# A change to a kernel

A Trainium2 kernel in raw Bass. Each change is traced through the code before it is run; then its result is given, and at the end why.

## The inputs

From the reference program:

~~~python
D_MODEL = 1024
BATCH = 1
SEQ = 256
DEPTH = 1
SSM_WIDTH = D_MODEL // 2
SSM_GROUP = 16
SSM_GROUPS = SSM_WIDTH // SSM_GROUP
SSM_STATE = 64
DT_MIN = 1e-3
DT_MAX = 1e-1
ATTN_HEADS = 8
HEAD_DIM = 64
ATTN_WIDTH = ATTN_HEADS * HEAD_DIM
MOBA_BLOCK = 256
MOBA_TOPK = 3
Q_CHUNK = 64
ROPE_THETA = 500000.0
ROT_DIM = HEAD_DIM // 4
IN_WIDTH = SSM_WIDTH + 3 * ATTN_WIDTH + 2 * D_MODEL
N_EXPERTS = 32
TOP_K = 4
D_FF = D_MODEL
SWIGLU_LIMIT = 7.0
SWIGLU_ALPHA = 1.702
EXPERT_ROWS = 256
RMS_EPS = 1e-5
kernel_name = 'hybrid_s5_moba_moe_block'
_drawn_inputs = setup_inputs
def setup_inputs(seed: int = 0) -> dict:
    key = jax.random.key(seed)
    ks = jax.random.split(key, 32)
    f32 = jnp.float32
    L, D, G, P, C = DEPTH, D_MODEL, SSM_GROUPS, SSM_STATE, SSM_GROUP
    def nrm(k, shape, scale):
        return jax.random.normal(k, shape, f32) * scale
    u01 = jax.random.uniform(ks[8], (L, G), f32)
    return {
        'x': nrm(ks[0], (BATCH, SEQ, D), 1.0),
        'c': nrm(ks[1], (BATCH, D), 1.0),
        'w_ada': nrm(ks[2], (L, D, 6 * D), D ** -0.5),
        'b_ada': nrm(ks[3], (L, 6 * D), 0.01),
        'g_mix': 1.0 + nrm(ks[4], (L, D), 0.01),
        'w_in': nrm(ks[5], (L, D, IN_WIDTH), D ** -0.5),
        'ssm_a_re': -0.5 + nrm(ks[6], (L, G, P), 0.01),
        'ssm_a_im': math.pi * jnp.arange(P, dtype=f32) + nrm(ks[7], (L, G, P), 0.01),
        'ssm_log_dt': math.log(DT_MIN) + u01 * (math.log(DT_MAX) - math.log(DT_MIN)),
        'ssm_b_re': nrm(ks[9], (L, G, P, C), (2 * C) ** -0.5),
        'ssm_b_im': nrm(ks[10], (L, G, P, C), (2 * C) ** -0.5),
        'ssm_c_re': nrm(ks[11], (L, G, C, P), (2 * P) ** -0.5),
        'ssm_c_im': nrm(ks[12], (L, G, C, P), (2 * P) ** -0.5),
        'ssm_d': nrm(ks[13], (L, SSM_WIDTH), 1.0),
        'w_glu': nrm(ks[14], (L, SSM_WIDTH, 2 * D), SSM_WIDTH ** -0.5),
        'w_attn_o': nrm(ks[15], (L, ATTN_WIDTH, D), ATTN_WIDTH ** -0.5),
        'w_out': nrm(ks[16], (L, D, D), D ** -0.5),
        'g_ffn': 1.0 + nrm(ks[17], (L, D), 0.01),
        'w_router': nrm(ks[18], (L, D, N_EXPERTS), D ** -0.5),
        'b_router': nrm(ks[19], (L, N_EXPERTS), 0.01),
        'w_gu': nrm(ks[20], (L, N_EXPERTS, D, 2 * D_FF), D ** -0.5),
        'b_gu': nrm(ks[21], (L, N_EXPERTS, 2 * D_FF), 0.01),
        'w_down': nrm(ks[22], (L, N_EXPERTS, D_FF, D), D_FF ** -0.5),
        'b_down': nrm(ks[23], (L, N_EXPERTS, D), 0.01),
        'g_final': 1.0 + nrm(ks[24], (D,), 0.01),
    }
def setup_inputs(seed=0):
    import zlib
    import numpy as np
    out = dict(_drawn_inputs(seed))
    spreads = {}
    factors = {'g_mix': 6.193,
     'ssm_a_re': 64.0,
     'ssm_log_dt': 20.947,
     'ssm_b_re': 22.472,
     'ssm_b_im': 32.195,
     'ssm_c_re': 25.152,
     'ssm_c_im': 22.018,
     'b_gu': 40.565,
     'b_down': 56.534,
     'g_final': 33.396,
     'ssm_a_im': 5.989,
     'g_ffn': 6.719,
     'b_router': 6.316}
    for name, (base, spread) in spreads.items():
        noise = np.random.default_rng([zlib.crc32(name.encode()), seed]).standard_normal(out[name].shape)
        drawn = base * np.exp(spread * noise) if base else spread * noise
        out[name] = jnp.asarray(drawn.astype(out[name].dtype))
    for name, factor in factors.items():
        out[name] = (out[name] * factor).astype(out[name].dtype)
    return out
~~~

## The kernel

This version passes the check below. Parts that the changes do not touch are left out, as marked.

~~~python
from contextlib import ExitStack
import numpy as np
import concourse.bass as bass
from concourse import mybir
F32 = mybir.dt.float32
I32 = mybir.dt.int32
ALU = mybir.AluOpType
ACT = mybir.ActivationFunctionType
AX = mybir.AxisListType
P = 128
D = 1024
T = 256
TT = T // P
KD = D // P
W = D // 2
KW = W // P
HEADS, HD = 8, 64
G, N, C = 32, 64, 16
ST = G * N // P
EXPERTS, TOPK = 32, 4
CAP = 64
OVER = 15
ITEMS = EXPERTS + OVER
COLS = ITEMS + 1
SLOTS = 12
SLOT = 2048
EPS = 1e-5
LIMIT, ALPHA = 7.0, 1.702
THETA = 500000.0
HALF = HD // 8
TWO_PI = 2.0 * np.pi
ROUND = 1.5 * 2.0 ** 23
C_TRI, C_SLOT, C_TRI32, C_ID32, C_Q, C_E, C_MB, C_SL = 0, 128, 192, 224, 256, 272, 273, 275
C_COS, C_SIN, C_CAUSAL = 280, 312, 344
C_ALL = 472
C_BIAS = 280
BF16 = mybir.dt.bfloat16
R_C, R_GMIX, R_D, R_ADA, R_WIDE, R_GFFN, R_ALL = 0, 8, 16, 20, 36, 68, 76
RUN = 4
H_COLS, H_SSM, H_ALL = P, P + R_ALL, 2 * P
SH1, SC1, GT1, SH2, SC2, GT2 = (8 * j for j in range(6))
def constants():
    c = np.zeros((P, C_ALL), np.float32)
    p = np.arange(P)
    inv = (1.0 / THETA ** (np.arange(0, 2 * HALF, 2, dtype=np.float32) / (2 * HALF))).astype(np.float32)
    ang = (np.arange(TT, dtype=np.float32)[None, :, None] * P + p.astype(np.float32)[:, None, None]) * inv[np.arange(2 * HALF) % HALF]
    c[:, C_COS:C_COS + 2 * HALF * TT] = np.cos(ang).reshape(P, -1)
    c[:, C_SIN:C_SIN + 2 * HALF * TT] = (np.sin(ang) * np.repeat([-1.0, 1.0], HALF)).reshape(P, -1)
    c[:, C_TRI:C_TRI + P] = p[:, None] < p[None, :]
    past = np.where(p[None, :] <= p[:, None], 0.0, -1e30)
    c[:, C_CAUSAL:C_CAUSAL + P] = past
    c[:, C_SLOT:C_SLOT + CAP] = np.arange(1, CAP + 1)
    e = np.arange(EXPERTS)
    c[:EXPERTS, C_TRI32:C_TRI32 + EXPERTS] = e[:, None] <= e[None, :]
    c[:, C_ID32:C_ID32 + EXPERTS] = (p % EXPERTS)[:, None] == e[None, :]
    c[:, C_SL] = p % CAP + 1
    c[:, C_Q:C_Q + OVER + 1] = np.arange(OVER + 1)
    c[:EXPERTS, C_E] = e
    c[:, C_MB:C_MB + 2] = (p // N)[:, None] == np.arange(2)
    return c
def head_layout(c, g_mix, ssm_d, b_ada, g_ffn, a_re, a_im, log_dt):
    head = np.zeros((P, H_ALL), np.float32)
    head[:, 0:P] = np.eye(P)
    cols = head[:, H_COLS:H_COLS + R_ALL]
    for at, v in ((R_C, c[0]), (R_GMIX, g_mix[0]), (R_D, ssm_d[0]), (R_ADA, b_ada[0, 0:2 * D])):
        cols[:, at:at + v.shape[0] // P] = v.reshape(-1, P).T
    wide = np.concatenate([b_ada[0, 2 * D:6 * D], g_ffn[0]]).reshape(-1, P, RUN)
    cols[:, R_WIDE:R_ALL] = wide.transpose(1, 0, 2).reshape(P, -1)
    for j, v in enumerate((a_re[0], a_im[0], np.repeat(log_dt[0], N))):
        head[:, H_SSM + ST * j:H_SSM + ST * j + ST] = v.reshape(ST, P).T
    return head
def first_layout(w_ada):
    w = w_ada[0, :, 0:2 * D].reshape(KD // 2, 2, P, 2, 2, RUN, P)
    return np.ascontiguousarray(w.transpose(4, 0, 2, 1, 5, 3, 6).reshape(KD, P, SLOT))
def b_layout(b_re, b_im):
    return np.concatenate([b[0].reshape(ST, 2, N, C).transpose(1, 2, 0, 3).reshape(P, ST * C) for b in (b_re, b_im)], axis=1)
def c_layout(c_re, c_im):
    out = np.zeros((2, N, 2, KW, 4, 2, C), np.float32)
    for r, w in enumerate((c_re, c_im)):
        w = w[0].reshape(KW, 4, 2, C, N)
        for q in range(2):
            out[q, :, r, :, :, q, :] = w[:, :, q].transpose(3, 0, 1, 2)
    return out.reshape(P, 2 * KW * P)
def build(nc, x, w_ada, w_in, w_glu, w_attn_o, w_out, w_router, b_router, w_gu, b_gu, w_down, b_down, g_final,
          const, head_in, first_in, b_laid, c_laid, out):
    ctx = ExitStack()
    def sb(name, shape, dt=F32):
        return ctx.enter_context(nc.sbuf_tensor(name, shape, dt))
    def sem(name):
        return ctx.enter_context(nc.semaphore(name))
# ... lines 91 to 93 left out
    hT = sb("hT", [P, KD, T])
    cst = sb("cst", [P, C_BIAS + D])
    ones = sb("ones", [P, P])
    mod = sb("mod", [P, 6 * KD])
    scale1 = sb("scale1", [P, KD])
    scale2 = sb("scale2", [P, KD])
    cond = sb("cond", [P, KD])
    condb = sb("condb", [P, KD, 32])
    stat = sb("stat", [P, 4, TT])
    head = sb("head", [P, H_ALL])
    ident, cols = head[:, 0:P], head[:, H_COLS:H_COLS + R_ALL]
# ... lines 105 to 118 left out
    BT = cut(2 * KW * P).rearrange("p (r m n) -> p r m n", r=2, m=KW)
    CT = cut(2 * KW * P).rearrange("p (r m n) -> p r m n", r=2, m=KW)
# ... lines 121 to 123 left out
    gbT = cut(KD * T).rearrange("p (m t) -> p m t", m=KD)
    z = cut(4 * 512).rearrange("p (b r n) -> p b r n", b=2, r=2)
    gates = z.rearrange("p b r n -> p (b r n)")
    gate_mix, gate_ffn = gates[:, 0:D], gates[:, D:D + D // 2]
    tmp = sb("tmp", [P, 2, 512])
    ptmp = sb("ptmp", [P, 512])
    first_row = [gbT.rearrange("p m t -> p (m t)")[:, 1536 + 256 * half:1792 + 256 * half] for half in range(2)]
    gluT = ecos.rearrange("p s t -> p (s t)")[:, 0:KW * T].rearrange("p (m t) -> p m t", m=KW)
    yaT = ecos.rearrange("p s t -> p (s t)")[:, 1024:3072].rearrange("p (m t) -> p m t", m=KD)
    sigb = ecos.rearrange("p s t -> p (s t)")[:, 3072:4096].rearrange("p (m t) -> p m t", m=KW)
# ... lines 134 to 138 left out
    mx = sb("mx", [P, 2, 8])
    identb, maskb = (condb[:, :, :].rearrange("p k n -> p (k n)").bitcast(BF16)[:, P * j:P * j + P] for j in range(2))
    def xT_bank(k):
        return ps[:, (2, 2, 3, 3, 4, 4, 7, 7)[k], (k % 2) * T:(k % 2) * T + T]
    def x2T_bank(i, k):
        b, n = ((0, k) if k < 4 else (1, k - 4)) if i == 0 else ((4, k) if k < 4 else (1 - k // 6, k % 2))
        return ps[:, b, P * n:P * n + P]
    def wide_order(ap):
        return ap.rearrange("p (a n b) -> p a b n", b=RUN, n=P)
    def down_pair(ap, g):
        return ap.rearrange("p (n q) -> p q n", q=4)[:, 2 * g:2 * g + 2, :]
    def rows_of(ap):
        return ap.rearrange("p (q n) -> p q n", q=2)
    def odd_last(ap):
        return ap.rearrange("p (m b) -> p b m", b=RUN)
# ... lines 154 to 162 left out
    def state(j):
        return sprm[:, j, :] if j < 5 else work[:, j - 5, :]
# ... lines 165 to 200 left out
    ps = ctx.enter_context(nc.psum_tensor("ps", [P, 8, 512], F32))
# ... lines 202 to 205 left out
    w_used = sem("w_used")
# ... lines 207 to 209 left out
    names = """x_in const_in head_in late_in gfin_in out_stored ones_set cond_set sprm_sb Bblk_set
# ... lines 211 to 215 left out
        act_set y_sb pw_up pw_sb pwT_set actT_up actT_sb comb_up comb_add sq3 fin_out
        curve_set angle_set pick_half hg_half up_c gate_s xh_set xr_set xm_set rstd_set
        x_split scale1_set turn turned row_max sqsum2 lnD lnA lnP
        cond_half ada_used Bsum_set mask_set phase_hi scale2_set hgl_up hgl_sb sums_set""".split()
    S = {n: sem(n) for n in names}
    def linker(eng, s):
        count = [0]
        def link(ins):
            count[0] += 1
            ins.then_inc(s, 1)
            eng.wait_ge(s, count[0])
        return link
    def square(eng, link, n, own):
        a, b = ecos[:, own, n // 2:n // 2 + 1], esin[:, own, n // 2:n // 2 + 1]
        c1, s1 = ecos[:, own, n + 1:n + 2], esin[:, own, n + 1:n + 2]
        link(eng.tensor_tensor(c1, a, a, ALU.mult))
        link(eng.tensor_tensor(s1, b, b, ALU.mult))
        link(eng.tensor_tensor(ecos[:, own, n:n + 1], c1, s1, ALU.subtract))
        link(eng.tensor_tensor(c1, a, b, ALU.mult))
        link(eng.tensor_tensor(esin[:, own, n:n + 1], c1, c1, ALU.add))
    def double(eng, link, n, own, scratch):
        w = min(ST // 2, 512 // n)
        for s in range(own.start, own.stop, w):
            shape = [P, w, n - 1]
            cn, sn = (e[:, s:s + w, n:n + 1].to_broadcast(shape) for e in (ecos, esin))
            ct, st = ecos[:, s:s + w, 1:n], esin[:, s:s + w, 1:n]
            t0, t1 = (scratch[r][:, 0:w * (n - 1)].rearrange("p (s t) -> p s t", s=w) for r in range(2))
            link(eng.tensor_tensor(t0, ct, cn, ALU.mult))
            link(eng.tensor_tensor(t1, st, sn, ALU.mult))
            link(eng.tensor_tensor(ecos[:, s:s + w, n + 1:2 * n], t0, t1, ALU.subtract))
            link(eng.tensor_tensor(t0, ct, sn, ALU.mult))
            link(eng.tensor_tensor(t1, st, cn, ALU.mult))
            link(eng.tensor_tensor(esin[:, s:s + w, n + 1:2 * n], t0, t1, ALU.add))
    LOW, HIGH = slice(0, ST // 2), slice(ST // 2, ST)
    def first_phase(eng, link, own):
        link(eng.memset(ecos[:, own, 0:1], 1.0))
        link(eng.memset(esin[:, own, 0:1], 0.0))
        link(eng.tensor_copy(ecos[:, own, 1:2], sprm[:, 1, own].unsqueeze(2)))
        link(eng.tensor_copy(esin[:, own, 1:2], sprm[:, 2, own].unsqueeze(2)))
    def kp(w):
        return w.rearrange("(k p) n -> p k n", p=P)
    ada, win, glu, wao, wo = kp(w_ada[0]), kp(w_in[0]), kp(w_glu[0]), kp(w_attn_o[0]), kp(w_out[0])
    def several(kind, *numbers):
        return [(kind, n) for n in numbers]
    order = several("first", 0, 1, 2, 3) + several("in", 0, 2) + several("first", 4, 5, 6, 7) + several("in", 1, *range(3, 15))
    order += several("ada", 0, 1, 2) + several("in", 15) + several("ada", 3, 4, 5) + several("ao", 0, 1) + several("ada", 6, 7)
    order += several("glu", 0, 1) + several("ada", 8, 9, 10) + several("glu", 2, 3) + several("ada", *range(11, 16)) + several("out", 0, 1, 2, 3)
    place = {o: n for n, o in enumerate(order)}
    PRE = len(order)
    use_order = several("first", 0, 1, 2, 3) + several("in", 0) + several("first", 4, 5, 6, 7) + several("in", 2, 1, *range(3, 16))
    use_order += several("ao", 0, 1) + several("glu", 0, 1, 2, 3) + several("out", 0, 1, 2, 3)
    done = {o: n + 1 for n, o in enumerate(use_order)}
    USED = len(use_order)
    def source(kind, n):
        if kind == "first":
            return first_in[n].rearrange("p (k n) -> p k n", k=2)
        if kind == "ada":
            return ada[:, n % KD:n % KD + 1, 2 * D * (1 + n // KD):2 * D * (2 + n // KD)]
        if kind == "in":
            return win[:, 4 * (n % 2):4 * (n % 2) + 4, W * (n // 2):W * (n // 2) + W]
        if kind == "ao":
            return wao[:, :, W * n:W * n + W]
        if kind == "glu":
            j = (0, 2, 1, 3)[n]
            return glu[:, :, W * j:W * j + W]
        return wo[:, 2 * n:2 * n + 2, :]
    PROJ_BANK = (0, 2, 0, 2, 0, 0, 0, 4)
    TURN_BANK = (2, 0)
    MOD_BANK = {1: 6, 2: 2}
    LAST_BANK = (6, 0)
    GU_PIECES, DN_PIECES = 4, 2
    PASS = GU_PIECES + DN_PIECES
    FINE, AHEAD, HALF_AHEAD, COARSE = 5, 6, 10, 28
    FINE_GU = 16 * 4
    WARM = (12, 5, 5, 2)
    EARLY = 4
# ... lines 292 to 303 left out
    def slot(n, k):
        return held(n).rearrange("p (k n) -> p k n", k=k)
    with nc.Block() as block:
        @block.sync
        def _(sp):
# ... lines 309 to 317 left out
            def load_piece(n):
                kind, number = order[n]
                src = source(kind, number)
                wait_free(n)
                sp.dma_start(slot(n, src.shape[1]), src).then_inc(arrived[n % SLOTS], 16)
# ... lines 323 to 333 left out
            def gu_row(e, par, j, b, s):
                k = 2 * (j % 2) + b
                sp.dma_start(gu_slot(par, j)[:, b:b + 1, :], gu_rows(e)[:, j // 2, k:k + 1]).then_inc(s, 16)
            def dn_two(e, j, b, s):
                sp.dma_start(dn_slot(j)[:, 2 * b:2 * b + 2, :], dn_rows(e)[:, j, 2 * b:2 * b + 2]).then_inc(s, 16)
            def half_gu(e, j, b):
                gu_row(e, e, j, b, gu_in[GU_PIECES * e + j])
            def half_dn(j, b):
                dn_two(0, j, b, dn_in[j])
            for n in range(place["in", 3] + 1):
                load_piece(n)
            sp.dma_start(cst[:, 0:C_ALL], const[:, :]).then_inc(S["const_in"], 16)
            sp.dma_start(b_in.rearrange("p r s c -> p (r s c)"), b_laid[:, :]).then_inc(S["const_in"], 16)
            sp.dma_start(CT.rearrange("p r m n -> p (r m n)"), c_laid[:, :]).then_inc(S["const_in"], 16)
            for n in range(place["in", 3] + 1, place["glu", 0]):
                load_piece(n)
            sp.wait_ge(S["sc_up"], HEADS // 2)
            half_gu(0, 0, 0)
# ... lines 352 to 442 left out
        def _(pe):
            mm = nc.tensor.matmul
            def take(kind, number):
                n = place[kind, number]
                pe.wait_ge(arrived[n % SLOTS], 16 * (n // SLOTS + 1))
                return n
            def warm(n):
                for _ in range(n):
                    mm(ps[:, 7, 0:P], ident, ident, start=True, stop=True, skip_group_check=True)
            pe.wait_ge(S["head_in"], 16)
            warm(WARM[0])
            pe.wait_ge(S["cond_set"], 1)
            def first_products(a):
                half = a // 4
                w = slot(take("first", a), 2 * RUN)
                for kk in range(2):
                    k = 2 * (a % 4) + kk
                    for j in range(RUN):
                        last = mm(ps[32 * j:32 * j + 32, 5 + half, 0:2 * P], condb[:, k, :], w[:, RUN * kk + j, :],
                                  start=(k == 0), stop=(k == KD - 1), skip_group_check=True)
                last.then_inc(w_used, 1)
            def first_columns(half):
                pe.wait_ge(S["modrow_sb"], half + 1)
                for cb in range(2):
                    last = nc.tensor.transpose(ps[:, 5 + half, P * cb:P * cb + P], first_row[half][:, P * cb:P * cb + P], ident)
                last.then_inc(S["modT_up"], 1)
            def x_columns(ks):
                for k in ks:
                    for i in range(TT):
                        last = nc.tensor.transpose(xT_bank(k)[:, P * i:P * i + P], xn_tok[:, i, P * k:P * k + P], ident)
                if ks[-1] % 4 == 3:
                    last.then_inc(S["xT_up"], 1)
            for a in range(3):
                first_products(a)
                if a < 2:
                    warm(WARM[1 + a])
            pe.wait_ge(S["xn1"], TT)
            x_columns(range(4))
            first_products(3)
            x_columns(range(4, 6))
            first_columns(0)
            x_columns(range(6, KD))
            def proj(g, h, part=(0, 1, 2, 3), ms=(0, 1, 2, 3)):
                n = take("in", 2 * g + h)
                w = slot(n, 4)
                b = PROJ_BANK[g]
                if h == 0 and part[0] == 0:
                    if g == 1:
                        pe.wait_ge(S["hD_sb"], 2)
                        pe.wait_ge(S["hA_sb"], 2)
                    elif 1 < g < 4:
                        pe.wait_ge(S["proj_sb"], g - 1)
                        if g == 3:
                            pe.wait_ge(S["turned_sb"], 1)
                    elif g == 4:
                        pe.wait_ge(S["turned_sb"], 2)
                    elif 4 < g < 7:
                        pe.wait_ge(S["proj_sb"], g)
                    elif g == 7:
                        pe.wait_ge(S["scanned"], 8 * KW)
                for kk in part:
                    k = 4 * h + kk
                    if g == 0:
                        pe.wait_ge(S["hA_sb" if k % 4 > 1 else "hD_sb"], 2 * h + k % 2 + 1)
                    if 1 <= g <= 3:
                        for i in range(ms[0] // 2, ms[-1] // 2 + 1):
                            last = mm(ps[:, b + i, :], hT[:, k, P * i:P * i + P], w[:, kk, :], start=(k == 0), stop=(k == KD - 1))
                    else:
                        for m in ms:
                            last = mm(ps[:, b + m // 2, (m % 2) * T:(m % 2) * T + T], w[:, kk, P * m:P * m + P], hT[:, k, :],
                                      start=(k == 0 and m % 2 == 0), stop=(k == KD - 1), skip_group_check=True)
                if part[-1] == 3 and ms[-1] == 3:
                    last.then_inc(w_used, 1)
# ... lines 516 to 539 left out
                                  xs[:, s // 2, r, T * (s % 2):T * (s % 2) + T], start=(r == 0), stop=(r == 1), skip_group_check=True)
                last.then_inc(S["xs_read"], 1)
            def b_columns():
                pe.wait_ge(S["mod1_sb"], 2)
                for r in range(2):
                    pe.wait_ge(S["Bblk_set"], 2 * r + 2)
                    for m in range(KW):
                        last = nc.tensor.transpose(ps[:, 6 + r, P * m:P * m + P],
                                                   Bblk[:, r, 4 * m:4 * m + 4].rearrange("p s q c -> p (s q c)"), ident)
                last.then_inc(S["BT_up"], 1)
            def turned_columns(n):
                pe.wait_ge(S["proj_sb"], 2 + n)
                pe.wait_ge(S["rotated"], n + 1)
                for m in range(KW):
                    for i in range(TT):
                        c0 = (m % 2) * T + P * i
                        last = nc.tensor.transpose(ps[:, TURN_BANK[n] + m // 2, c0:c0 + P], (q_tok, k_tok)[n][:, i, P * m:P * m + P], ident)
                last.then_inc(S["turned_up"], 1)
            HEAD_BANK = (2, 3)
# ... lines 559 to 587 left out
                        last = mm(ps[a:a + HD, 7, P * i:T], v_tok[:, i, HD * n:HD * n + HD], probT[:, h, T * i:T + P * i],
                                  start=(i == 0), stop=(i == 1), skip_group_check=True)
                last.then_inc(S["o_up"], 1)
            proj(0, 0)
            first_products(4)
            for kk in range(3):
                proj(1, 0, (kk,))
                first_products(5 + kk)
            proj(1, 0, (3,), (0, 1))
            first_columns(1)
            proj(1, 0, (3,), (2, 3))
            proj(0, 1)
            proj(1, 1)
            proj(2, 0)
            b_columns()
            turned_columns(0)
# ... lines 604 to 629 left out
                              start=True, stop=True, skip_group_check=True)
                last.then_inc(S["row_up"], 1)
            def modulation_columns(n):
                pe.wait_ge(S["modrow_sb"], 2 + n)
                for cb in range(4):
                    last = nc.tensor.transpose(ps[:, MOD_BANK[n], P * cb:P * cb + P], modrow.rearrange("p (n b) -> p b n", b=RUN)[:, cb, :], ident)
                last.then_inc(S["modT_up"], 1)
# ... lines 637 to 946 left out
        def _(act):
# ... lines 948 to 960 left out
                link(nc.scalar.activation(hT[:, 4 * i:4 * i + 4, :].rearrange("p k t -> p (k t)"), x_tok[:, i, :], ACT.Square,
                                          accum_out=stat[:, 0, i:i + 1]))
            nc.scalar.activation(stat[:, 1, :], stat[:, 0, :], ACT.Sqrt, bias=stat[:, 3, 0:1], scale=1.0 / D).then_inc(S["sq1"], 1)
            def first_row_copy(half):
                act.wait_ge(w_used, done["first", 4 * half + 3])
                nc.scalar.copy(first_row[half], ps[:, 5 + half, 0:T]).then_inc(S["modrow_sb"], 1)
            def first_hidden(half):
                act.wait_ge(S["mod1_sb"], half + 1)
                act.wait_ge(S["scale1_set"], half + 1)
                act.wait_ge(S["xT_up"], half + 1)
                for k in (4 * half + 2, 4 * half + 3):
                    nc.scalar.activation(hT[:, k, :], xT_bank(k), ACT.Identity,
                                         bias=mod[:, SH1 + k:SH1 + k + 1], scale=scale1[:, k:k + 1]).then_inc(S["hA_sb"], 1)
            first_row_copy(0)
            first_hidden(0)
            first_row_copy(1)
            first_hidden(1)
            def projected(g, dst):
                b = PROJ_BANK[g]
                act.wait_ge(w_used, done["in", 2 * g + 1])
                nc.scalar.copy(dst, ps[:, b:b + 2, :].rearrange("p b (m t) -> p (b m) t", t=dst.shape[2])).then_inc(S["proj_sb"], 1)
            def turned(n):
                act.wait_ge(S["turned_up"], n + 1)
                b = TURN_BANK[n]
                nc.scalar.copy((qT, kT)[n], ps[:, b:b + 2, :].rearrange("p b (m t) -> p (b m) t", t=T)).then_inc(S["turned_sb"], 1)
# ... lines 986 to 1034 left out
            def row_copy(n):
                act.wait_ge(S["row_up"], (1, 3)[n - 1])
                if n == 2:
                    act.wait_ge(S["modT_up"], 3)
                nc.scalar.copy(modrow, ps[:, MOD_BANK[n], :]).then_inc(S["modrow_sb"], 1)
            def sigmoid_b(h):
                act.wait_ge(w_used, done["glu", 2 * h + 1])
                if h == 1:
                    act.wait_ge(S["ya_set"], 1)
                b = 6 - 4 * h
                nc.scalar.activation(sigb, ps[:, b:b + 2, :].rearrange("p b (m t) -> p (b m) t", t=T), ACT.Sigmoid).then_inc(S["sigb_set"], 1)
# ... lines 1046 to 1141 left out
            nc.gpsimd.tensor_copy(identb, ident).then_inc(S["mask_set"], 1)
            nc.gpsimd.tensor_copy(maskb, cst[:, C_CAUSAL:C_CAUSAL + P]).then_inc(S["mask_set"], 1)
# ... lines 1144 to 1160 left out
        def _(dve):
            link = linker(dve, S["lnD"])
            V = nc.vector
# ... lines 1164 to 1172 left out
            def mod_group(ap, n):
                return ap[:, 2 * KD * n:2 * KD * (n + 1)].rearrange("p (j c) -> p c j", j=4)
            def modT(bank):
                return ps[:, bank, :].rearrange("p (c j r) -> p c j r", c=4, j=4)[:, :, :, 0]
            def first_part(ap, half):
                return ap[:, 0:2 * KD].rearrange("p (s h j) -> p s h j", s=2, h=2)[:, :, half, :]
            def firstT(half):
                return ps[:, 5 + half, 0:T].rearrange("p (s j r) -> p s j r", s=2, j=4)[:, :, :, 0]
            dve.wait_ge(S["curve_set"], 1)
            V.tensor_tensor(state(5), are, state(13), ALU.mult).then_inc(S["angle_set"], 1)
            link(V.tensor_tensor(state(6), aim, state(13), ALU.mult))
# ... lines 1184 to 1200 left out
            def normalized():
                dve.wait_ge(S["sq1"], 1)
                link(V.reciprocal(stat[:, 2, :], stat[:, 1, :]))
                for i in range(TT):
                    V.tensor_scalar(xn_tok[:, i, :], x_tok[:, i, :], stat[:, 2, i:i + 1], None, ALU.mult).then_inc(S["xn1"], 1)
            def coefficients():
                link(V.tensor_tensor(state(8), state(0), state(1), ALU.mult))
                link(V.tensor_tensor(state(9), state(0), state(2), ALU.mult))
                link(V.tensor_scalar(state(8), state(8), -1.0, None, ALU.add))
                link(V.tensor_tensor(state(11), state(8), are, ALU.mult))
                link(V.tensor_tensor(state(12), state(9), aim, ALU.mult))
                link(V.tensor_tensor(state(11), state(11), state(12), ALU.add))
                link(V.tensor_tensor(state(3), state(11), state(10), ALU.mult))
                link(V.tensor_tensor(state(11), state(9), are, ALU.mult))
                link(V.tensor_tensor(state(12), state(8), aim, ALU.mult))
                link(V.tensor_tensor(state(11), state(11), state(12), ALU.subtract))
                link(V.tensor_tensor(state(4), state(11), state(10), ALU.mult))
            def first_modulation(half):
                dve.wait_ge(S["modT_up"], half + 1)
                V.tensor_tensor(first_part(mod, half), firstT(half), first_part(cols[:, R_ADA:R_ADA + 2 * KD], half),
                                ALU.add).then_inc(S["mod1_sb"], 1)
                dve.wait_ge(S["mod1_sb"], half + 1)
                k4 = slice(4 * half, 4 * half + 4)
                V.scalar_tensor_tensor(scale1[:, k4], mod[:, SC1 + 4 * half:SC1 + 4 * half + 4], 1.0,
                                       cols[:, R_GMIX + 4 * half:R_GMIX + 4 * half + 4], ALU.add, ALU.mult).then_inc(S["scale1_set"], 1)
                dve.wait_ge(S["scale1_set"], half + 1)
                dve.wait_ge(S["xT_up"], half + 1)
                for k in (4 * half, 4 * half + 1):
                    V.tensor_scalar(hT[:, k, :], xT_bank(k), scale1[:, k:k + 1],
                                    mod[:, SH1 + k:SH1 + k + 1], ALU.mult, ALU.add).then_inc(S["hD_sb"], 1)
            def level(n):
                square(V, link, n, LOW)
                double(V, link, n, LOW, (tmp[:, 0], tmp[:, 1]) if n < T // 2 else (ptmp, probs))
            first_phase(V, link, LOW)
            level(2)
            normalized()
            level(4)
            square(V, link, 8, LOW)
            first_modulation(0)
            double(V, link, 8, LOW, (tmp[:, 0], tmp[:, 1]))
            level(16)
            level(32)
            coefficients()
            square(V, link, T // 4, LOW)
            first_modulation(1)
            double(V, link, T // 4, LOW, (tmp[:, 0], tmp[:, 1]))
            dve.wait_ge(S["const_in"], 48)
            cr = sprm[:, 3, :].unsqueeze(2).to_broadcast([P, ST, C])
            ci = sprm[:, 4, :].unsqueeze(2).to_broadcast([P, ST, C])
# ... lines 1250 to 1253 left out
                V.tensor_tensor(b_sum(r), t0, t1, ALU.subtract if r == 0 else ALU.add).then_inc(S["Bsum_set"], 1)
                dve.wait_ge(S["Bsum_set"], r + 1)
            def rotary(n):
                heads = (q_tok, k_tok)[n].rearrange("p i (h d) -> p i h d", d=HD)[:, :, :, 0:2 * HALF]
                t = tmp[:, 0, 0:TT * HEADS * 2 * HALF].rearrange("p (i h e) -> p i h e", i=TT, h=HEADS)
                cos, sin = (cst[:, c:c + 2 * HALF * TT].rearrange("p (i e) -> p i e", i=TT).unsqueeze(2).to_broadcast([P, TT, HEADS, 2 * HALF])
                            for c in (C_COS, C_SIN))
                lower, upper = slice(0, HALF), slice(HALF, 2 * HALF)
                dve.wait_ge(S["proj_sb"], 2 + n)
                link(V.tensor_tensor(t[:, :, :, lower], heads[:, :, :, upper], sin[:, :, :, lower], ALU.mult))
                link(V.tensor_tensor(t[:, :, :, upper], heads[:, :, :, lower], sin[:, :, :, upper], ALU.mult))
                link(V.tensor_tensor(heads, heads, cos, ALU.mult))
                V.tensor_tensor(heads, heads, t, ALU.add).then_inc(S["rotated"], 1)
                dve.wait_ge(S["rotated"], n + 1)
            square(V, link, T // 2, LOW)
            double(V, link, T // 2, slice(0, ST // 4), (ptmp, probs))
            dve.wait_ge(S["Bblk_set"], 4)
            rotary(0)
# ... lines 1272 to 1312 left out
                V.scalar_tensor_tensor(uT[:, m, :], uT[:, m, :], cols[:, R_D + m:R_D + m + 1],
                                       ps[:, 6, (m % 2) * T:(m % 2) * T + T], ALU.mult, ALU.add).then_inc(S["y_skip"], 1)
            def modulation(n):
                dve.wait_ge(S["modT_up"], n + 2)
                V.tensor_tensor(mod_group(mod, n), modT(MOD_BANK[n]), mod_group(cols[:, R_ADA:R_ADA + 6 * KD], n),
                                ALU.add).then_inc(S["mod2_sb"], 1)
                dve.wait_ge(S["mod2_sb"], n)
                if n == 2:
                    V.scalar_tensor_tensor(scale2[:, :], mod[:, SC2:SC2 + KD], 1.0, cols[:, R_GFFN:R_GFFN + KD], ALU.add, ALU.mult).then_inc(S["scale2_set"], 1)
                    dve.wait_ge(S["scale2_set"], 1)
# ... lines 1323 to 1571 left out
_INS = ["x", "w_ada", "w_in", "w_glu", "w_attn_o", "w_out", "w_router", "b_router", "w_gu", "b_gu", "w_down", "b_down", "g_final"]
def kernel(**inputs):
# ... lines 1574 to 1576 left out
    arrays = {f"in_{n}": np.ascontiguousarray(inputs[n]) for n in _INS}
    arrays["in_const"] = constants()
    arrays["in_head"] = head_layout(*(np.asarray(inputs[n]) for n in ("c", "g_mix", "ssm_d", "b_ada", "g_ffn", "ssm_a_re", "ssm_a_im", "ssm_log_dt")))
    arrays["in_first"] = first_layout(np.asarray(inputs["w_ada"]))
    arrays["in_b"] = b_layout(*(np.asarray(inputs[n]) for n in ("ssm_b_re", "ssm_b_im")))
    arrays["in_c"] = c_layout(*(np.asarray(inputs[n]) for n in ("ssm_c_re", "ssm_c_im")))
    args = [nc.dram_tensor(n, a.shape, F32, kind="ExternalInput").ap() for n, a in arrays.items()]
    out = nc.dram_tensor("out_0", (1, T, D), F32, kind="ExternalOutput").ap()
# ... lines 1585 to 1588 left out
~~~

## The check

Each version is built for the chip and then run in the instruction-level simulator with its race detector on. The run must end, and the outputs must be finite and agree with the reference within bounds. A version can fail by a data race, a semaphore race, a deadlock, NaN or inf, wrong values, a read of memory that it has not written, or a refusal by the build. The simulator fills memory that was never written with NaN and refuses most reads of bytes that still belong to an earlier tile. The race detector takes semaphore waits and drains, with what follows from them, as order. Queue order serves between TensorE's matmuls and transposes, except in the row-tile case below; on another engine it does not order a compute instruction's write after an earlier compute instruction's read, whatever the distance. It also counts as data races, when nothing orders them, two engines on one PSUM bank and 32-partition quadrant, reads included; two matmuls from different row tiles of one tiling mode into one bank and quadrant; and two Pool instructions in which different Q7 cores both read or both write the same 16 partitions, the cores being counted from each operand's start partition. A wait on an engine's compute instruction covers its earlier compute instructions. Most reads of SBUF or PSUM bytes last written under another tensor's name are refused, padding included.

## Change 1, to the kernel above

~~~diff
--- before.py
+++ after.py
@@ -70,8 +70,11 @@
         head[:, H_SSM + ST * j:H_SSM + ST * j + ST] = v.reshape(ST, P).T
     return head
 def first_layout(w_ada):
-    w = w_ada[0, :, 0:2 * D].reshape(KD // 2, 2, P, 2, 2, RUN, P)
-    return np.ascontiguousarray(w.transpose(4, 0, 2, 1, 5, 3, 6).reshape(KD, P, SLOT))
+    w = w_ada[0, :, 0:2 * D].reshape(2, 4, P, 2, 4, T)
+    return np.ascontiguousarray(w.transpose(4, 0, 2, 1, 3, 5).reshape(KD, P, SLOT))
+def pair_layout(w_in):
+    w = w_in[0, :, 0:2 * W].reshape(4, 2, P, 2 * W)
+    return np.ascontiguousarray(w.transpose(0, 2, 1, 3).reshape(4, P, SLOT))
 def b_layout(b_re, b_im):
     return np.concatenate([b[0].reshape(ST, 2, N, C).transpose(1, 2, 0, 3).reshape(P, ST * C) for b in (b_re, b_im)], axis=1)
 def c_layout(c_re, c_im):
@@ -82,7 +85,7 @@
             out[q, :, r, :, :, q, :] = w[:, :, q].transpose(3, 0, 1, 2)
     return out.reshape(P, 2 * KW * P)
 def build(nc, x, w_ada, w_in, w_glu, w_attn_o, w_out, w_router, b_router, w_gu, b_gu, w_down, b_down, g_final,
-          const, head_in, first_in, b_laid, c_laid, out):
+          const, head_in, first_in, pair_in, b_laid, c_laid, out):
     ctx = ExitStack()
     def sb(name, shape, dt=F32):
         return ctx.enter_context(nc.sbuf_tensor(name, shape, dt))
@@ -127,7 +130,7 @@
     gate_mix, gate_ffn = gates[:, 0:D], gates[:, D:D + D // 2]
     tmp = sb("tmp", [P, 2, 512])
     ptmp = sb("ptmp", [P, 512])
-    first_row = [gbT.rearrange("p m t -> p (m t)")[:, 1536 + 256 * half:1792 + 256 * half] for half in range(2)]
+    first_row = [gbT.rearrange("p m t -> p (m t)")[:, 1536 + P * quarter:1536 + P * quarter + P] for quarter in range(4)]
     gluT = ecos.rearrange("p s t -> p (s t)")[:, 0:KW * T].rearrange("p (m t) -> p m t", m=KW)
     yaT = ecos.rearrange("p s t -> p (s t)")[:, 1024:3072].rearrange("p (m t) -> p m t", m=KD)
     sigb = ecos.rearrange("p s t -> p (s t)")[:, 3072:4096].rearrange("p (m t) -> p m t", m=KW)
@@ -139,7 +142,7 @@
     mx = sb("mx", [P, 2, 8])
     identb, maskb = (condb[:, :, :].rearrange("p k n -> p (k n)").bitcast(BF16)[:, P * j:P * j + P] for j in range(2))
     def xT_bank(k):
-        return ps[:, (2, 2, 3, 3, 4, 4, 7, 7)[k], (k % 2) * T:(k % 2) * T + T]
+        return ps[:, (4, 7)[k % 2], 0:T]
     def x2T_bank(i, k):
         b, n = ((0, k) if k < 4 else (1, k - 4)) if i == 0 else ((4, k) if k < 4 else (1 - k // 6, k % 2))
         return ps[:, b, P * n:P * n + P]
@@ -216,7 +219,7 @@
         act_set y_sb pw_up pw_sb pwT_set actT_up actT_sb comb_up comb_add sq3 fin_out
         curve_set angle_set pick_half hg_half up_c gate_s xh_set xr_set xm_set rstd_set
         x_split scale1_set turn turned row_max sqsum2 lnD lnA lnP
-        cond_half ada_used Bsum_set mask_set phase_hi scale2_set hgl_up hgl_sb sums_set""".split()
+        cond_half u_up ada_used Bsum_set mask_set phase_hi scale2_set hgl_up hgl_sb sums_set""".split()
     S = {n: sem(n) for n in names}
     def linker(eng, s):
         count = [0]
@@ -257,18 +260,21 @@
     ada, win, glu, wao, wo = kp(w_ada[0]), kp(w_in[0]), kp(w_glu[0]), kp(w_attn_o[0]), kp(w_out[0])
     def several(kind, *numbers):
         return [(kind, n) for n in numbers]
-    order = several("first", 0, 1, 2, 3) + several("in", 0, 2) + several("first", 4, 5, 6, 7) + several("in", 1, *range(3, 15))
+    order = [("uq" if j == 2 else "first", q if j == 2 else 2 * q + j) for q in range(4) for j in (0, 1, 2)] + several("in", *range(4, 15))
     order += several("ada", 0, 1, 2) + several("in", 15) + several("ada", 3, 4, 5) + several("ao", 0, 1) + several("ada", 6, 7)
     order += several("glu", 0, 1) + several("ada", 8, 9, 10) + several("glu", 2, 3) + several("ada", *range(11, 16)) + several("out", 0, 1, 2, 3)
     place = {o: n for n, o in enumerate(order)}
     PRE = len(order)
-    use_order = several("first", 0, 1, 2, 3) + several("in", 0) + several("first", 4, 5, 6, 7) + several("in", 2, 1, *range(3, 16))
+    use_order = several("first", 0, 1, 2, 3) + several("uq", 0) + several("first", 4, 5) + several("uq", 1) + several("first", 6, 7)
+    use_order += several("uq", 2, 3) + several("in", *range(4, 16))
     use_order += several("ao", 0, 1) + several("glu", 0, 1, 2, 3) + several("out", 0, 1, 2, 3)
     done = {o: n + 1 for n, o in enumerate(use_order)}
     USED = len(use_order)
     def source(kind, n):
         if kind == "first":
-            return first_in[n].rearrange("p (k n) -> p k n", k=2)
+            return first_in[n].rearrange("p (k n) -> p k n", k=4)
+        if kind == "uq":
+            return pair_in[n].rearrange("p (k n) -> p k n", k=2)
         if kind == "ada":
             return ada[:, n % KD:n % KD + 1, 2 * D * (1 + n // KD):2 * D * (2 + n // KD)]
         if kind == "in":
@@ -340,12 +346,12 @@
                 gu_row(e, e, j, b, gu_in[GU_PIECES * e + j])
             def half_dn(j, b):
                 dn_two(0, j, b, dn_in[j])
-            for n in range(place["in", 3] + 1):
+            for n in range(place["uq", 3] + 1):
                 load_piece(n)
             sp.dma_start(cst[:, 0:C_ALL], const[:, :]).then_inc(S["const_in"], 16)
             sp.dma_start(b_in.rearrange("p r s c -> p (r s c)"), b_laid[:, :]).then_inc(S["const_in"], 16)
             sp.dma_start(CT.rearrange("p r m n -> p (r m n)"), c_laid[:, :]).then_inc(S["const_in"], 16)
-            for n in range(place["in", 3] + 1, place["glu", 0]):
+            for n in range(place["uq", 3] + 1, place["glu", 0]):
                 load_piece(n)
             sp.wait_ge(S["sc_up"], HEADS // 2)
             half_gu(0, 0, 0)
@@ -453,44 +459,55 @@
             warm(WARM[0])
             pe.wait_ge(S["cond_set"], 1)
             def first_products(a):
-                half = a // 4
-                w = slot(take("first", a), 2 * RUN)
-                for kk in range(2):
-                    k = 2 * (a % 4) + kk
-                    for j in range(RUN):
-                        last = mm(ps[32 * j:32 * j + 32, 5 + half, 0:2 * P], condb[:, k, :], w[:, RUN * kk + j, :],
+                quarter, k4 = a // 2, a % 2
+                if quarter > 1 and k4 == 0:
+                    pe.wait_ge(S["mod1_sb"], quarter - 1)
+                w = slot(take("first", a), 4)
+                for kk in range(4):
+                    k = 4 * k4 + kk
+                    for j in range(4):
+                        last = mm(ps[32 * j:32 * j + 32, 5 + quarter % 2, 0:P], condb[:, k, :], w[:, kk, P * j:P * j + P],
                                   start=(k == 0), stop=(k == KD - 1), skip_group_check=True)
                 last.then_inc(w_used, 1)
-            def first_columns(half):
-                pe.wait_ge(S["modrow_sb"], half + 1)
-                for cb in range(2):
-                    last = nc.tensor.transpose(ps[:, 5 + half, P * cb:P * cb + P], first_row[half][:, P * cb:P * cb + P], ident)
-                last.then_inc(S["modT_up"], 1)
-            def x_columns(ks):
-                for k in ks:
+            def first_columns(quarter):
+                pe.wait_ge(S["modrow_sb"], quarter + 1)
+                nc.tensor.transpose(ps[:, 5 + quarter % 2, 0:P], first_row[quarter], ident).then_inc(S["modT_up"], 1)
+            def x_columns(quarter):
+                if quarter == 0:
+                    pe.wait_ge(S["xn1"], TT)
+                else:
+                    pe.wait_ge(S["hD_sb"], quarter)
+                    pe.wait_ge(S["hA_sb"], quarter)
+                for k in (2 * quarter, 2 * quarter + 1):
                     for i in range(TT):
                         last = nc.tensor.transpose(xT_bank(k)[:, P * i:P * i + P], xn_tok[:, i, P * k:P * k + P], ident)
-                if ks[-1] % 4 == 3:
-                    last.then_inc(S["xT_up"], 1)
-            for a in range(3):
-                first_products(a)
-                if a < 2:
-                    warm(WARM[1 + a])
-            pe.wait_ge(S["xn1"], TT)
-            x_columns(range(4))
-            first_products(3)
-            x_columns(range(4, 6))
+                last.then_inc(S["xT_up"], 1)
+            def pair(g, k):
+                w = slot(take("uq", k // 2), 2)
+                pe.wait_ge(S["hA_sb" if k % 2 else "hD_sb"], k // 2 + 1)
+                b = PROJ_BANK[g]
+                if g == 0:
+                    for m in range(4):
+                        last = mm(ps[:, b + m // 2, (m % 2) * T:(m % 2) * T + T], w[:, k % 2, P * m:P * m + P], hT[:, k, :],
+                                  start=(k == 0 and m % 2 == 0), stop=(k == KD - 1), skip_group_check=True)
+                    if k == KD - 1:
+                        last.then_inc(S["u_up"], 1)
+                else:
+                    for i in range(TT):
+                        last = mm(ps[:, b + i, :], hT[:, k, P * i:P * i + P], w[:, k % 2, W:2 * W], start=(k == 0), stop=(k == KD - 1))
+                    if k % 2 == 1:
+                        last.then_inc(w_used, 1)
+            first_products(0)
+            warm(WARM[1])
+            first_products(1)
+            x_columns(0)
             first_columns(0)
-            x_columns(range(6, KD))
             def proj(g, h, part=(0, 1, 2, 3), ms=(0, 1, 2, 3)):
                 n = take("in", 2 * g + h)
                 w = slot(n, 4)
                 b = PROJ_BANK[g]
                 if h == 0 and part[0] == 0:
-                    if g == 1:
-                        pe.wait_ge(S["hD_sb"], 2)
-                        pe.wait_ge(S["hA_sb"], 2)
-                    elif 1 < g < 4:
+                    if g < 4:
                         pe.wait_ge(S["proj_sb"], g - 1)
                         if g == 3:
                             pe.wait_ge(S["turned_sb"], 1)
@@ -502,9 +519,7 @@
                         pe.wait_ge(S["scanned"], 8 * KW)
                 for kk in part:
                     k = 4 * h + kk
-                    if g == 0:
-                        pe.wait_ge(S["hA_sb" if k % 4 > 1 else "hD_sb"], 2 * h + k % 2 + 1)
-                    if 1 <= g <= 3:
+                    if g <= 3:
                         for i in range(ms[0] // 2, ms[-1] // 2 + 1):
                             last = mm(ps[:, b + i, :], hT[:, k, P * i:P * i + P], w[:, kk, :], start=(k == 0), stop=(k == KD - 1))
                     else:
@@ -540,7 +555,7 @@
                                   xs[:, s // 2, r, T * (s % 2):T * (s % 2) + T], start=(r == 0), stop=(r == 1), skip_group_check=True)
                 last.then_inc(S["xs_read"], 1)
             def b_columns():
-                pe.wait_ge(S["mod1_sb"], 2)
+                pe.wait_ge(S["mod1_sb"], 4)
                 for r in range(2):
                     pe.wait_ge(S["Bblk_set"], 2 * r + 2)
                     for m in range(KW):
@@ -588,16 +603,17 @@
                         last = mm(ps[a:a + HD, 7, P * i:T], v_tok[:, i, HD * n:HD * n + HD], probT[:, h, T * i:T + P * i],
                                   start=(i == 0), stop=(i == 1), skip_group_check=True)
                 last.then_inc(S["o_up"], 1)
-            proj(0, 0)
-            first_products(4)
-            for kk in range(3):
-                proj(1, 0, (kk,))
-                first_products(5 + kk)
-            proj(1, 0, (3,), (0, 1))
-            first_columns(1)
-            proj(1, 0, (3,), (2, 3))
-            proj(0, 1)
-            proj(1, 1)
+            for q in range(3):
+                pair(0, 2 * q)
+                pair(1, 2 * q)
+                first_products(2 * q + 2)
+                first_products(2 * q + 3)
+                x_columns(q + 1)
+                pair(0, 2 * q + 1)
+                first_columns(q + 1)
+                pair(1, 2 * q + 1)
+            pair(0, 6), pair(0, 7)
+            pair(1, 6), pair(1, 7)
             proj(2, 0)
             b_columns()
             turned_columns(0)
@@ -630,7 +646,7 @@
                               start=True, stop=True, skip_group_check=True)
                 last.then_inc(S["row_up"], 1)
             def modulation_columns(n):
-                pe.wait_ge(S["modrow_sb"], 2 + n)
+                pe.wait_ge(S["modrow_sb"], 4 + n)
                 for cb in range(4):
                     last = nc.tensor.transpose(ps[:, MOD_BANK[n], P * cb:P * cb + P], modrow.rearrange("p (n b) -> p b n", b=RUN)[:, cb, :], ident)
                 last.then_inc(S["modT_up"], 1)
@@ -961,23 +977,25 @@
                 link(nc.scalar.activation(hT[:, 4 * i:4 * i + 4, :].rearrange("p k t -> p (k t)"), x_tok[:, i, :], ACT.Square,
                                           accum_out=stat[:, 0, i:i + 1]))
             nc.scalar.activation(stat[:, 1, :], stat[:, 0, :], ACT.Sqrt, bias=stat[:, 3, 0:1], scale=1.0 / D).then_inc(S["sq1"], 1)
-            def first_row_copy(half):
-                act.wait_ge(w_used, done["first", 4 * half + 3])
-                nc.scalar.copy(first_row[half], ps[:, 5 + half, 0:T]).then_inc(S["modrow_sb"], 1)
-            def first_hidden(half):
-                act.wait_ge(S["mod1_sb"], half + 1)
-                act.wait_ge(S["scale1_set"], half + 1)
-                act.wait_ge(S["xT_up"], half + 1)
-                for k in (4 * half + 2, 4 * half + 3):
-                    nc.scalar.activation(hT[:, k, :], xT_bank(k), ACT.Identity,
-                                         bias=mod[:, SH1 + k:SH1 + k + 1], scale=scale1[:, k:k + 1]).then_inc(S["hA_sb"], 1)
-            first_row_copy(0)
-            first_hidden(0)
-            first_row_copy(1)
-            first_hidden(1)
+            def first_row_copy(quarter):
+                act.wait_ge(w_used, done["first", 2 * quarter + 1])
+                nc.scalar.copy(first_row[quarter], ps[:, 5 + quarter % 2, 0:P]).then_inc(S["modrow_sb"], 1)
+            def first_hidden(quarter):
+                act.wait_ge(S["mod1_sb"], quarter + 1)
+                act.wait_ge(S["scale1_set"], quarter + 1)
+                act.wait_ge(S["xT_up"], quarter + 1)
+                k = 2 * quarter + 1
+                nc.scalar.activation(hT[:, k, :], xT_bank(k), ACT.Identity,
+                                     bias=mod[:, SH1 + k:SH1 + k + 1], scale=scale1[:, k:k + 1]).then_inc(S["hA_sb"], 1)
+            for quarter in range(4):
+                first_row_copy(quarter)
+                first_hidden(quarter)
             def projected(g, dst):
                 b = PROJ_BANK[g]
-                act.wait_ge(w_used, done["in", 2 * g + 1])
+                if g == 0:
+                    act.wait_ge(S["u_up"], 1)
+                else:
+                    act.wait_ge(w_used, done["uq", 3] if g == 1 else done["in", 2 * g + 1])
                 nc.scalar.copy(dst, ps[:, b:b + 2, :].rearrange("p b (m t) -> p (b m) t", t=dst.shape[2])).then_inc(S["proj_sb"], 1)
             def turned(n):
                 act.wait_ge(S["turned_up"], n + 1)
@@ -1035,7 +1053,7 @@
             def row_copy(n):
                 act.wait_ge(S["row_up"], (1, 3)[n - 1])
                 if n == 2:
-                    act.wait_ge(S["modT_up"], 3)
+                    act.wait_ge(S["modT_up"], 5)
                 nc.scalar.copy(modrow, ps[:, MOD_BANK[n], :]).then_inc(S["modrow_sb"], 1)
             def sigmoid_b(h):
                 act.wait_ge(w_used, done["glu", 2 * h + 1])
@@ -1174,10 +1192,10 @@
                 return ap[:, 2 * KD * n:2 * KD * (n + 1)].rearrange("p (j c) -> p c j", j=4)
             def modT(bank):
                 return ps[:, bank, :].rearrange("p (c j r) -> p c j r", c=4, j=4)[:, :, :, 0]
-            def first_part(ap, half):
-                return ap[:, 0:2 * KD].rearrange("p (s h j) -> p s h j", s=2, h=2)[:, :, half, :]
-            def firstT(half):
-                return ps[:, 5 + half, 0:T].rearrange("p (s j r) -> p s j r", s=2, j=4)[:, :, :, 0]
+            def first_part(ap, quarter):
+                return ap[:, 0:2 * KD].rearrange("p (s q j) -> p s q j", s=2, q=4)[:, :, quarter, :]
+            def firstT(quarter):
+                return ps[:, 5 + quarter % 2, 0:P].rearrange("p (s j r) -> p s j r", s=2, j=2)[:, :, :, 0]
             dve.wait_ge(S["curve_set"], 1)
             V.tensor_tensor(state(5), are, state(13), ALU.mult).then_inc(S["angle_set"], 1)
             link(V.tensor_tensor(state(6), aim, state(13), ALU.mult))
@@ -1215,35 +1233,38 @@
                 link(V.tensor_tensor(state(12), state(8), aim, ALU.mult))
                 link(V.tensor_tensor(state(11), state(11), state(12), ALU.subtract))
                 link(V.tensor_tensor(state(4), state(11), state(10), ALU.mult))
-            def first_modulation(half):
-                dve.wait_ge(S["modT_up"], half + 1)
-                V.tensor_tensor(first_part(mod, half), firstT(half), first_part(cols[:, R_ADA:R_ADA + 2 * KD], half),
+            def first_modulation(quarter):
+                dve.wait_ge(S["modT_up"], quarter + 1)
+                V.tensor_tensor(first_part(mod, quarter), firstT(quarter), first_part(cols[:, R_ADA:R_ADA + 2 * KD], quarter),
                                 ALU.add).then_inc(S["mod1_sb"], 1)
-                dve.wait_ge(S["mod1_sb"], half + 1)
-                k4 = slice(4 * half, 4 * half + 4)
-                V.scalar_tensor_tensor(scale1[:, k4], mod[:, SC1 + 4 * half:SC1 + 4 * half + 4], 1.0,
-                                       cols[:, R_GMIX + 4 * half:R_GMIX + 4 * half + 4], ALU.add, ALU.mult).then_inc(S["scale1_set"], 1)
-                dve.wait_ge(S["scale1_set"], half + 1)
-                dve.wait_ge(S["xT_up"], half + 1)
-                for k in (4 * half, 4 * half + 1):
-                    V.tensor_scalar(hT[:, k, :], xT_bank(k), scale1[:, k:k + 1],
-                                    mod[:, SH1 + k:SH1 + k + 1], ALU.mult, ALU.add).then_inc(S["hD_sb"], 1)
+                dve.wait_ge(S["mod1_sb"], quarter + 1)
+                k = 2 * quarter
+                V.scalar_tensor_tensor(scale1[:, k:k + 2], mod[:, SC1 + k:SC1 + k + 2], 1.0,
+                                       cols[:, R_GMIX + k:R_GMIX + k + 2], ALU.add, ALU.mult).then_inc(S["scale1_set"], 1)
+                dve.wait_ge(S["scale1_set"], quarter + 1)
+                dve.wait_ge(S["xT_up"], quarter + 1)
+                V.tensor_scalar(hT[:, k, :], xT_bank(k), scale1[:, k:k + 1],
+                                mod[:, SH1 + k:SH1 + k + 1], ALU.mult, ALU.add).then_inc(S["hD_sb"], 1)
             def level(n):
                 square(V, link, n, LOW)
                 double(V, link, n, LOW, (tmp[:, 0], tmp[:, 1]) if n < T // 2 else (ptmp, probs))
+            scratch = (tmp[:, 0], tmp[:, 1])
             first_phase(V, link, LOW)
             level(2)
             normalized()
             level(4)
-            square(V, link, 8, LOW)
             first_modulation(0)
-            double(V, link, 8, LOW, (tmp[:, 0], tmp[:, 1]))
-            level(16)
+            coefficients()
+            level(8)
+            square(V, link, 16, LOW)
+            first_modulation(1)
+            double(V, link, 16, LOW, scratch)
             level(32)
-            coefficients()
             square(V, link, T // 4, LOW)
-            first_modulation(1)
-            double(V, link, T // 4, LOW, (tmp[:, 0], tmp[:, 1]))
+            first_modulation(2)
+            double(V, link, T // 4, LOW, scratch)
+            square(V, link, T // 2, LOW)
+            first_modulation(3)
             dve.wait_ge(S["const_in"], 48)
             cr = sprm[:, 3, :].unsqueeze(2).to_broadcast([P, ST, C])
             ci = sprm[:, 4, :].unsqueeze(2).to_broadcast([P, ST, C])
@@ -1265,7 +1286,6 @@
                 link(V.tensor_tensor(heads, heads, cos, ALU.mult))
                 V.tensor_tensor(heads, heads, t, ALU.add).then_inc(S["rotated"], 1)
                 dve.wait_ge(S["rotated"], n + 1)
-            square(V, link, T // 2, LOW)
             double(V, link, T // 2, slice(0, ST // 4), (ptmp, probs))
             dve.wait_ge(S["Bblk_set"], 4)
             rotary(0)
@@ -1313,7 +1333,7 @@
                 V.scalar_tensor_tensor(uT[:, m, :], uT[:, m, :], cols[:, R_D + m:R_D + m + 1],
                                        ps[:, 6, (m % 2) * T:(m % 2) * T + T], ALU.mult, ALU.add).then_inc(S["y_skip"], 1)
             def modulation(n):
-                dve.wait_ge(S["modT_up"], n + 2)
+                dve.wait_ge(S["modT_up"], n + 4)
                 V.tensor_tensor(mod_group(mod, n), modT(MOD_BANK[n]), mod_group(cols[:, R_ADA:R_ADA + 6 * KD], n),
                                 ALU.add).then_inc(S["mod2_sb"], 1)
                 dve.wait_ge(S["mod2_sb"], n)
@@ -1578,6 +1598,7 @@
     arrays["in_const"] = constants()
     arrays["in_head"] = head_layout(*(np.asarray(inputs[n]) for n in ("c", "g_mix", "ssm_d", "b_ada", "g_ffn", "ssm_a_re", "ssm_a_im", "ssm_log_dt")))
     arrays["in_first"] = first_layout(np.asarray(inputs["w_ada"]))
+    arrays["in_pair"] = pair_layout(np.asarray(inputs["w_in"]))
     arrays["in_b"] = b_layout(*(np.asarray(inputs[n]) for n in ("ssm_b_re", "ssm_b_im")))
     arrays["in_c"] = c_layout(*(np.asarray(inputs[n]) for n in ("ssm_c_re", "ssm_c_im")))
     args = [nc.dram_tensor(n, a.shape, F32, kind="ExternalInput").ap() for n, a in arrays.items()]
~~~

### Trace

1. The diff in order.
- `first_layout` becomes quarter × k-half pieces, and `pair_layout` plus `in_pair` are new.
- `build` gains `pair_in`.
- `first_row` becomes four 128-column pieces of `gbT`.
- `xT_bank` goes to banks 4 and 7.
- Semaphore `u_up` is new.
- `order`, `use_order` and `source` gain "uq", and the load cut moves to `place["uq", 3]`.
- PE: `first_products`, `first_columns`, `x_columns` and the new `pair` use banks 5/6, 4/7 and 0–3.
- `proj` loses its g 0 and g 1 waits.
- `b_columns` waits for `mod1_sb` 4.
- `modulation_columns`, `row_copy` and `modulation` counts shift by two.
- ACT: the row copy and hidden step run per quarter, and `projected` uses `u_up`.
- DVE: `first_part`, `firstT` and `first_modulation` are per quarter. `coefficients` and `square(T // 2)` move earlier.

2. Does the ada layout fit its consumer? Rows split as (k4, kk, P) and columns as (s, quarter, 256). `transpose(4, 0, 2, 1, 3, 5)` gives piece 2·quarter+k4, then p, kk, s, 256, which is 2048 per partition. `first_products(a)` takes `quarter, k4 = a // 2, a % 2` and `w[:, kk, P*j:P*j+P]`, so j = 2s + jj. The output on partitions 32j holds s-part column 256·quarter + 128·jj + n. After the transpose, `firstT` picks columns 32·(2s+jj). `first_part` is (s q j), column 8s+2·quarter+jj. With SH1=0 and SC1=8 this matches `mod`, and `cols` has the same order. All 128 partitions of the bank are written, since `condb[:, k, :]` is 32 wide and j runs 0–3.

3. Does the pair layout fit? `reshape(4, 2, P, 2 * W)` transposed gives [4, P, 2, 1024]. `pair` uses `w[:, k % 2, P*m:...]` for g 0 and `W:2*W` for g 1, matching the old `win` columns. Piece k//2 holds row blocks 2(k//2) and 2(k//2)+1. `slot(n, src.shape[1])` has k=2 on both sides. The array order const, head, first, pair, b, c matches the signature; the call itself is left out.

4. Piece positions. The old list put `in 3` at index 11; the new list has 12 pieces (0–11), with `uq 3` at 11. Then `in 4..14` are 12–22, as before, so later slots are unchanged. The first 12 need no freed slot. Actual `w_used` increments: first 0, 1 before the loop; q=0: first 2, 3, uq 0 (at `pair(1, 1)`); q=1: first 4, 5, uq 1; q=2: first 6, 7, uq 2; then uq 3 at `pair(1, 7)`. `use_order` reads first 0–3, uq 0, first 4, 5, uq 1, first 6, 7, uq 2, 3. The two lists are equal. Since `pair(0, ·)` precedes `pair(1, ·)` on a piece, the uq increment comes after both uses. `wait_free` is left out.

5. Banks 5 and 6. Quarter 0 products go to bank 5. ACT copies after `w_used` ≥ 2, and PE transposes after `modrow_sb` ≥ 1. DVE reads after `modT_up` ≥ 1 and raises `mod1_sb`. Quarter 2 (a=4) goes back to bank 5; could it meet DVE's read? `pe.wait_ge(S["mod1_sb"], quarter - 1)` waits for 1, DVE's quarter 0 read. Quarter 3 waits for 2, DVE's quarter 1 read of bank 6. ACT copy thresholds are 2, 4, 7, 10, each the second piece of its quarter. `b_columns` enters bank 6 after `mod1_sb` ≥ 4, the last DVE read.

6. Banks 4 and 7. `warm` writes bank 7 on the same queue before `x_columns(0)`, with full-array tiles. DVE reads bank 4 for k even and ACT reads bank 7 for k odd, both after `xT_up`, which rises once both banks are written. The next quarter waits `hD_sb` ≥ quarter and `hA_sb` ≥ quarter. `b_columns` also enters bank 7: ACT's last read raises `hA_sb` to 4, and `pair(0, 7)` had waited for 4. Closed.

7. Banks 0–3. For g 0, k=0, m=0 starts bank 0 and m=1 finds clear bits and overwrites; m=2 and m=3 do the same in bank 1. The Trainium skill's PSUM page states that `first_mm` clears the whole bank on the written quadrants, so this holds. g 1 starts each bank once. ACT reads banks 0–1 after `u_up`, raised by the last g 0 matmul, while PE is in banks 2–3. `proj(2, 0)` waits `proj_sb` ≥ 1 before bank 0, and `turned_columns(0)` waits 2 before bank 2. The removed g 1 wait on hidden values is replaced by the per-k wait in `pair`. From `proj(2, 0)` on, all of `hT` is covered, as hD 4 and hA 4 were waited for.

8. Can the loop deadlock? q=0: `pair(0, 0)` needs hD 1, from `first_modulation(0)`, which needs modT 1 and xT 1, both already issued. First 2 and 3 need no wait, and `x_columns(1)` needs hD 1, hA 1. `pair(0, 1)` needs hA 1. `first_columns(1)` needs `modrow_sb` 2, an ACT copy behind `first_hidden(0)` and `w_used` 4. q=1 needs hD 2 from `first_modulation(1)`: modT 2 and xT 2 were raised in q=0. q=2: hD 3, mod1 2, hA 3, modrow 4. The last calls need hD 4 and hA 4. Nothing waits on a later PE instruction.

9. Counters. `modT_up` gives 4 first increments, so `modulation(1)` waits 5 and `row_copy(2)` waits 5. `modrow_sb` 4 + n fits `row_copy(n)`. The hD and hA totals stay 4. `xT_up` total grows to 4; any wait on it or on `mod1_sb` in left-out lines would change meaning. One place left open is the Pool write of `identb` over `condb`, whose preceding waits are left out.

10. Shared `mod` and `scale1`. DVE at quarter 1 writes columns 2, 3, 10, 11, and ACT at quarter 0 reads column 1; at quarter 2 DVE writes 4, 5, 12, 13 against 3. They are disjoint. `scale1[:, k:k + 2]` is likewise disjoint, and `scale1_set` is waited for before use. `first_row` pieces end at 2048, inside `gbT`, and do not overlap. DVE and ACT write `hT` after ACT's linked Square writes: `sq1` gave DVE that order.

11. Is `coefficients` too early? It formerly followed `first_modulation(0)` with only DVE links between; now it follows it directly. No cross-engine wait ahead of it is dropped, so its inputs stand under the same order. `square(V, link, T // 2, LOW)` reads column 64 (written by `square(T // 4)`) and writes 128 and 129. The doubling at 64 stops at 127, and its links end before the square. The B-sum scratch `t0, t1` is left out.

12. Weighing. No fault followed from the printed lines. The riskiest new access is the reuse of banks 5 and 6 for quarters 2 and 3, closed by `pe.wait_ge(S["mod1_sb"], quarter - 1)`, with banks 4 and 7 closed by the `hD_sb`/`hA_sb` waits. What remains is a stale count or an alias in left-out lines. The forecast is a pass.

Verdict before the run: it passes the check (chance of passing: 82 in 100).

### Result

The version passed the check. It also gave the right result on a Trainium2 chip.

## Why change 1 passed

A near version failed with a data race:

~~~text
PsumBankConflict: PSUM bank conflict (core 0): DVE READ(ps) and the earlier Activation READ(ps) both use PSUM bank 4, partitions 0-31, and nothing orders them: the earlier instruction is Activation instruction #11 and engine DVE is only synchronized with Activation instructions through #10.
Prior Instruction I-3451 : ACT Activation wait:S[xT_up]>=1 out=[dt.float32@hT_set+256:[[2048, 128], [1, 256]]] in=[dt.float32@ps_set+2304:[[4096, 128], [1, 256]], dt.float32@mod_set+1:[[48, 128], [1, 1]], dt.float32@scale1_set+1:[[8, 128], [1, 1]], 0] func=ActivationFunctionType.Identity  update:S[hA_sb]++1
[cut]
~~~

From that version to this one:

~~~diff
--- before.py
+++ after.py
@@ -143,5 +143,5 @@
     identb, maskb = (condb[:, :, :].rearrange("p k n -> p (k n)").bitcast(BF16)[:, P * j:P * j + P] for j in range(2))
     def xT_bank(k):
-        return ps[:, (4, 7)[k // 2 % 2], (k % 2) * T:(k % 2) * T + T]
+        return ps[:, (4, 7)[k % 2], 0:T]
     def x2T_bank(i, k):
         b, n = ((0, k) if k < 4 else (1, k - 4)) if i == 0 else ((4, k) if k < 4 else (1 - k // 6, k % 2))
@@ -476,7 +476,7 @@
                 if quarter == 0:
                     pe.wait_ge(S["xn1"], TT)
-                elif quarter > 1:
-                    pe.wait_ge(S["hD_sb"], quarter - 1)
-                    pe.wait_ge(S["hA_sb"], quarter - 1)
+                else:
+                    pe.wait_ge(S["hD_sb"], quarter)
+                    pe.wait_ge(S["hA_sb"], quarter)
                 for k in (2 * quarter, 2 * quarter + 1):
                     for i in range(TT):
~~~

The easiest place to break is where two engines take the transposed x out of PSUM at once. After one `xT_up` increment, DVE's `first_modulation` reads the even k and ACT's `first_hidden` reads the odd k, with nothing ordering the two reads. `return ps[:, (4, 7)[k % 2], 0:T]` keeps DVE in bank 4 and ACT in bank 7.

The near version used `(4, 7)[k // 2 % 2]`, so both reads of a quarter shared a bank. The message's ACT read starts at ps+2304 = 4·512 + 256 with `mod_set+1` and output hT+256: k=1 in the second half of bank 4. The DVE instruction is not named; likely it is the `tensor_scalar` for k=0 at ps+2048. Disjoint columns do not help. The rule comes from the check and the message, and the Trainium skill's PSUM page agrees: two engines on one bank and quadrant collide, reads against reads included.

Both banks are now refilled every quarter, so `x_columns` must wait for the previous quarter: `hD_sb` and `hA_sb` ≥ `quarter`. The near version alternated banks, and `quarter - 1` from quarter 2 on was enough for it. The new split with those older waits is not run. In the original kernel, DVE had banks 2 and 4, ACT banks 3 and 7.

The trace in hindsight. The forecast was right. Step 6 decided it: it sets down that DVE reads bank 4 for even k and ACT bank 7 for odd k, then closes the refill by the `hD_sb`/`hA_sb` waits. It never asks whether the two simultaneous reads could share a bank, and step 12 ranks banks 5 and 6 first.

Step 8 is false in "First 2 and 3 need no wait": `first_products` calls `take`, which waits on `arrived`. Pieces 0–11 need no freed slot, so no cycle follows.

The recounted orders, thresholds 2, 4, 7, 10 and the totals of 4 hold. Steps 4, 9 and 11 left doubts on unprinted lines (`wait_free`, other waits on `xT_up` or `mod1_sb`, the writes over `condb`, the B-sum scratch); the pass settles these for the check.

To carry over. When a change regroups PSUM tiles that DVE and ACT evacuate after one shared semaphore, check that each engine's reads fall in separate banks (or quadrants), and recount the refill wait for the new reuse distance.
